# A change to a kernel

A Trainium2 kernel in raw Bass. Each change is traced through the code before it is run; then its result is given, and at the end why.

## The inputs

From the reference program:

~~~python
D_MODEL = 1024
BATCH = 1
SEQ = 1024
DEPTH = 1
HEAD_DIM = 64
Q_BLOCK = 128
CONV_WIDTH = 3
CONV_CH = 256
DSA_HEADS = 4
IDX_HEADS = 4
IDX_DIM = 64
DSA_TOPK_MAX = 256
FOX_HEADS = 4
SWA_HEADS = 4
SWA_KV_HEADS = 2
WINDOW = 128
N_BRANCH = 4
BRANCH_WIDTH = 256
D_FF = -(-8 * D_MODEL // (3 * 256)) * 256
RMS_EPS = 1e-6
N_MOD = 6
IN_SIZES = (
    CONV_CH, CONV_CH, CONV_CH,
    DSA_HEADS * HEAD_DIM, HEAD_DIM, HEAD_DIM,
    IDX_HEADS * IDX_DIM, IDX_DIM, IDX_HEADS,
    FOX_HEADS * HEAD_DIM, FOX_HEADS * HEAD_DIM, FOX_HEADS * HEAD_DIM, FOX_HEADS,
    SWA_HEADS * HEAD_DIM, SWA_KV_HEADS * HEAD_DIM, SWA_KV_HEADS * HEAD_DIM,
    N_BRANCH * D_MODEL,
)
IN_WIDTH = sum(IN_SIZES)
kernel_name = "hybrid_gated_parallel_mixers"
_drawn_inputs = setup_inputs
def setup_inputs(seed: int = 0) -> dict:
    key = jax.random.key(seed)
    ks = jax.random.split(key, 16)
    nrm = lambda k, shape, s: jax.random.normal(k, shape, jnp.float32) * s
    return {
        "x": nrm(ks[0], (BATCH, SEQ, D_MODEL), 1.0),
        "c": nrm(ks[1], (BATCH, D_MODEL), 1.0),
        "w_ada": nrm(ks[2], (DEPTH, D_MODEL, N_MOD * D_MODEL), 0.5 * D_MODEL ** -0.5),
        "b_ada": nrm(ks[3], (DEPTH, N_MOD * D_MODEL), 0.02),
        "norm_g": 1.0 + nrm(ks[4], (DEPTH, 4, D_MODEL), 0.05),
        "w_in": nrm(ks[5], (DEPTH, D_MODEL, IN_WIDTH), D_MODEL ** -0.5),
        "conv_w": nrm(ks[6], (DEPTH, CONV_WIDTH, CONV_CH), CONV_WIDTH ** -0.5),
        "fox_bias": 2.0 + nrm(ks[7], (DEPTH, FOX_HEADS), 0.5),
        "swa_sinks": nrm(ks[8], (DEPTH, SWA_HEADS), 0.5),
        "w_branch": nrm(ks[9], (DEPTH, N_BRANCH, BRANCH_WIDTH, D_MODEL), BRANCH_WIDTH ** -0.5),
        "w_o": nrm(ks[10], (DEPTH, D_MODEL, D_MODEL), D_MODEL ** -0.5),
        "w_gate": nrm(ks[11], (DEPTH, D_MODEL, D_FF), D_MODEL ** -0.5),
        "w_up": nrm(ks[12], (DEPTH, D_MODEL, D_FF), D_MODEL ** -0.5),
        "w_down": nrm(ks[13], (DEPTH, D_FF, D_MODEL), D_FF ** -0.5),
    }
def setup_inputs(seed=0):
    import zlib
    import numpy as np
    out = dict(_drawn_inputs(seed))
    spreads = {}
    factors = {'fox_bias': 2.905, 'swa_sinks': 8.0}
    for name, (base, spread) in spreads.items():
        noise = np.random.default_rng([zlib.crc32(name.encode()), seed]).standard_normal(out[name].shape)
        drawn = base * np.exp(spread * noise) if base else spread * noise
        out[name] = __import__('jax').numpy.asarray(drawn.astype(out[name].dtype))
    for name, factor in factors.items():
        out[name] = (out[name] * factor).astype(out[name].dtype)
    return out
~~~

## The kernel

This version passes the check below. Parts that the changes do not touch are left out, as marked.

~~~python
from contextlib import ExitStack, contextmanager
import concourse.bass as bass
from concourse import mybir
F32 = mybir.dt.float32
F32R = mybir.dt.float32r
BF16 = mybir.dt.bfloat16
ALU = mybir.AluOpType
ACT = mybir.ActivationFunctionType
P = 128
D = 1024
L = 1024
KT = D // P
TT = L // P
HALF = 512
HD = 64
HEADS = 4
BW = 256
BT = BW // P
FF = -(-8 * D // (3 * 256)) * 256
FT = FF // P
FG = FT // 2
# ... lines 22 to 29 left out
VN = 456
T_IDX, T_CONV, T_FOX, T_SWA, T_AFS = 0, 3, 9, 13, 16
T_DSA = T_AFS + 3 * KT
T_GD = T_DSA + 2
# ... lines 34 to 41 stand in the diff
FFN_FIRST = (0, 1, 3, 5, 2, 4)
ADA_LATE = [(chunk, k) for k in range(KT) for chunk in (2, 3, 4)] + [(2, KT)] + [(5, k) for k in range(KT + 1)]
# ... lines 44 to 48 left out
class Order:
    def __init__(self, eng, sem):
        self.eng, self.sem, self.base, self.k = eng, sem, 0, 0
    def mark(self, ins):
        ins.then_inc(self.sem, 1)
        self.k += 1
    def wait(self):
        self.eng.wait_ge(self.sem, self.base + self.k)
    def then_wait(self, ins):
        self.mark(ins)
        self.wait()
    @contextmanager
    def loop(self, n, per):
        start = self.base + self.k
        with self.eng.Fori(0, n) as i:
            self.base, self.k = start + i * per, 0
            yield i
            assert self.k == per, (self.k, per)
        self.base, self.k = start + n * per, 0
def build(nc, x, w_z, w_v, w_gates, w_o, w_ffn, w_ada, cols, rows, per_head, consts, window_bias, distance, out):
    with ExitStack() as ctx:
        def sb(name, shape, dt=F32):
            return ctx.enter_context(nc.sbuf_tensor(name, shape, dt))
# ... lines 72 to 84 stand in the diff
        col_pack = sb("col_pack", [P, 62])
# ... lines 86 to 102 left out
        lf = sb("lf", [P, 3, TT * HEADS])
# ... lines 104 to 114 stand in the diff
        conv_w = col_pack[:, 56:62].rearrange("p (c k) -> p c k", c=2)
        fox_b, sinks = head_pack[:, 0:4], head_pack[:, 4:8]
        h_hi, h_lo = h_t[:, 0], h_t[:, 1]
# ... lines 118 to 124 left out
        sc_at, at = {}, TT * VN
# ... lines 126 to 132 left out
        x1 = region_b[:, :].rearrange("p (t n) -> p t n", t=8)
# ... lines 134 to 140 left out
        act2 = [sig, prj]
        def y_hi(buf):
            return y_t[:, buf, 0]
        def y_lo(buf):
            return y_t[:, buf, 1]
# ... lines 146 to 162 left out
        fox_keys = [(stacks[T_FOX + 2 + i][1], (stacks[T_FOX + 2 + i][2][0], odd_lo[:, :])) for i in range(2)]
# ... lines 164 to 169 stand in the diff
        s_pack = sem("s_pack")
# ... lines 171 to 174 left out
        s_raw = [sem("s_raw0"), sem("s_raw1")]
        s_rawv = [sem("s_rawv0"), sem("s_rawv1")]
        s_w_hi = sem("s_w_hi")
        s_w_lo = sem("s_w_lo")
# ... lines 179 to 189 left out
        s_h = sem("s_h")
        s_v = sem("s_v")
        s_vn = sem("s_vn")
        s_z = sem("s_z")
# ... lines 194 to 218 left out
        s_t = sem("s_t")
# ... lines 220 to 237 left out
        s_x1 = sem("s_x1")
        s_silu2 = sem("s_silu2")
# ... lines 240 to 245 stand in the diff
        s_yroot = sem("s_yroot")
# ... lines 247 to 251 left out
        fox_units = [("fox", b, 2 * pair + j) for pair in range(2) for b in reversed(range(TT)) for j in range(2)]
# ... lines 253 to 255 left out
        def group_of(u):
            kind, b, h = units[u]
# ... lines 258 to 303 left out
        def _(sp):
# ... lines 305 to 312 left out
            def tile_load(T, src, i=0, step=0):
                if T >= 2:
                    sp.wait_ge(s_w_lo, T - 1 + i * step)
                sp.dma_start(raw[:, T % 2, 0:src.shape[-1]], src).then_inc(s_raw[T % 2], 16)
# ... lines 317 to 357 left out
            sp.wait_ge(s_spill, 16 * KT)
            for dt in range(KT):
                sp.dma_start(z[:, dt], mix_dram[:, dt, :]).then_inc(s_refill, 16)
            for row in range(2):
                sp.dma_start(g_row[row], rows[2 + row:3 + row, :].partition_broadcast(P)).then_inc(s_rows, 16)
            for k in range(KT):
# ... lines 364 to 366 left out
                tile_load(T, w_gates[3 * KT + T - T_GD] if T < T_WO else w_o[T - T_WO])
            for T in range(T_WO + 2, T_FFN):
                tile_load(T, w_o[T - T_WO])
            sp.wait_ge(s_mod, 4)
            sp.wait_ge(s_g_row, 2)
# ... lines 372 to 391 stand in the diff
                    c = slice(half * HALF, (half + 1) * HALF)
                    mm = product(o, w_t[:, slot, 0, w], w_t[:, slot, 1, w], m_hi[:, k, c], m_lo[:, k, c],
                                 k == 0, k == n - 1)
                    if read is not None:
                        mm.then_inc(read, 1)
                    if between is not None:
                        between(k)
                return mm
            def turn_x(t):
# ... lines 401 to 403 left out
                for k in range(KT):
                    mm = pe.transpose(ps[:, 2 * (t % 2) + k // 4, (k % 4) * P:(k % 4 + 1) * P],
# ... lines 406 to 671 left out
            pe.wait_ge(s_x1, 4)
# ... lines 673 to 675 left out
            pe.wait_ge(s_x1, 5)
# ... lines 677 to 679 left out
            pe.wait_ge(s_x1, 6)
# ... lines 681 to 683 left out
            second_values_read(3)
# ... lines 685 to 695 stand in the diff
                    pe.wait_ge(s_a if up else s_silu2, n - 1)
                if j >= 2:
                    hi, lo = wide_a[:, 2 * (j - 2)], wide_a[:, 2 * (j - 2) + 1]
                else:
                    hi, lo = w_t[:, (T_FFN + j) % 2, 0], w_t[:, (T_FFN + j) % 2, 1]
                c = slice(half * HALF, (half + 1) * HALF)
                for k in range(KT):
                    w = slice(k * P, (k + 1) * P)
# ... lines 704 to 728 stand in the diff
            first_half(0, 0)
            pe.wait_ge(s_x1, 8)
            norm_x1(7)
            pe.wait_ge(s_w_lo, T_FFN + 2)
            second_values_read(5)
            first_half(1, 0)
            for j in range(2, 4):
                pe.wait_ge(s_w_lo, T_FFN + j + 1)
                first_half(j, 0)
# ... lines 738 to 752 stand in the diff
            def split_hi(T, i=0, step=0, n=None):
                act.wait_ge(s_raw[T % 2], 16 * (T // 2 + 1) + i * (8 * step))
                if T >= 2:
                    act.wait_ge(s_z, 2 * (T - 1) + i * (2 * step))
                n = n or width(T)
                act.activation(w_t[:, T % 2, 0, 0:n], raw[:, T % 2, 0:n], ACT.Copy).then_inc(s_w_hi, 1)
            def z_half(T, half):
                if half == 0:
                    split_hi(T + 1)
                act.wait_ge(s_z, 2 * T + half + 1)
                if T in stacks:
                    c = slice(half * HALF, (half + 1) * HALF)
                    if T == T_FOX and half == 0:
                        act.wait_ge(s_conv, BT)
                    if T == T_FOX + 2 and half == 0:
                        act.wait_ge(s_key_out, 32)
                    for rows_, dst, _ in stack_parts(T):
                        ins = act.activation(dst[rows_, c], ps[rows_, half, :], ACT.Copy, scale=stack_scale(T))
# ... lines 771 to 791 left out
            def square_sum(src, col, squares):
                order.then_wait(act.activation(squares, src, ACT.Square, accum_out=stat[:, col:col + 1]))
            def banks(b):
                return ps[:, b:b + 2, :].rearrange("p a n -> p (a n)")
# ... lines 796 to 936 left out
            def first_split(j):
                T = T_FFN + j
# ... lines 939 to 945 stand in the diff
            def o_root(t):
                act.wait_ge(s_z, 2 * (T_WO + t + 1))
                square_sum(o_banks(t).rearrange("p a (b n) -> p a b n", b=2), TT + t, waste)
                roots(TT + t, TT + t + 1, s_oroot)
            def x1_root(t):
                act.wait_ge(s_x1, t + 1)
                square_sum(x1[:, t].rearrange("p (a b n) -> p a b n", a=2, b=2), 2 * TT + t, waste)
                roots(2 * TT + t, 2 * TT + t + 1, s_root)
            def h_values(t):
                act.wait_ge(s_ht, TT + t + 1)
                act.wait_ge(s_h, 2 * (TT + t))
                for kk in range(KT // 2, KT):
                    ins = act.activation(h_tmp[:, kk * P:(kk + 1) * P],
# ... lines 959 to 978 left out
            first_split(2)
# ... lines 980 to 1036 stand in the diff
            order = Order(pool, pool_order)
            pool.memset(eps[:, :], EPS).then_inc(s_mix, 1)
            def split_lo(T, i=0, step=0, n=None):
                n = n or width(T)
                pool.wait_ge(s_w_hi, T + 1 + i * step)
                pool.tensor_tensor(w_t[:, T % 2, 1, 0:n], raw[:, T % 2, 0:n],
                                   w_t[:, T % 2, 0, 0:n].bitcast(F32), ALU.subtract).then_inc(s_w_lo, 1)
            def h_lo_part(v):
                pool.wait_ge(s_h_hi, v + 1)
                t, kh = (v // 2) % TT, v % 2
                at = (slice(None), slice(4 * kh, 4 * kh + 4), slice(t * P, (t + 1) * P))
                pool.tensor_tensor(h_lo[at], h_tmp[:, kh * HALF:(kh + 1) * HALF].rearrange("p (k n) -> p k n", k=4),
                                   h_hi[at].bitcast(F32), ALU.subtract).then_inc(s_h, 1)
            part = vw_half[0]
# ... lines 1051 to 1136 left out
            def first_split_lo(j):
                T = T_FFN + j
# ... lines 1139 to 1148 stand in the diff
            for t in range(TT):
                h_lo_part(2 * (TT + t))
# ... lines 1151 to 1190 stand in the diff
        @block.vector
        def _(dve):
            order = Order(dve, dve_order)
            dve.wait_ge(s_pack, 48)
            dve.tensor_copy(ident_b[:, :], ident)
            order.mark(dve.tensor_copy(tri_b[:, :], tri))
            def ada(n, k, dst):
                dve.wait_ge(s_ada[n % 3], 16 * (n // 3 + 1))
                src, s = ada_raw[n % 3], silu_c[:, k:k + 1] if k < KT else 1.0 / P
                if k == 0:
                    ins = dve.tensor_scalar(dst, src, s, None, ALU.mult)
                else:
                    dve.wait_ge(s_ada_used, n - (2 if 2 * KT <= n < ADA_G1 else 0))
                    ins = dve.scalar_tensor_tensor(dst, src, s, dst, ALU.mult, ALU.add)
# ... lines 1205 to 1467 left out
            def second_norm(t):
                dve.wait_ge(s_root, TT + t + 1)
                c = 2 * TT + t
                order.then_wait(dve.reciprocal(rstd[:, c:c + 1], root[:, c:c + 1]))
# ... lines 1472 to 1477 left out
            for t, turned in ((3, (0,)), (4, (1, 2)), (5, (3,)), (6, (4,)), (7, (5,))):
                residual(t)
                for u in turned:
                    h_values(TT + u, 2)
# ... lines 1482 to 1511 stand in the diff
                ffn_group(i, False)
# ... lines 1513 to 1518 stand in the diff
    import numpy as np
# ... lines 1520 to 1539 left out
    at = [sum(sizes[:i]) for i in range(len(sizes))]
# ... lines 1541 to 1564 left out
        gate, up = ([tile(w, span(f * P)) for f in (2 * i, 2 * i + 1)] for w in (w_gate, w_up))
        ffn += [gate[0], up[0], down[0], gate[1], down[1], up[1]]
    w_ffn = np.stack(ffn)
# ... lines 1568 to 1590 left out
~~~

## The check

Each version is built for the chip and then run in the instruction-level simulator with its race detector on. The run must end, and the outputs must be finite and agree with the reference within bounds. A version can fail by a data race, a semaphore race, a deadlock, NaN or inf, wrong values, a read of memory that it has not written, or a refusal by the build. The simulator fills memory that was never written with NaN and refuses most reads of bytes that still belong to an earlier tile. The race detector takes semaphore waits and drains, with what follows from them, as order. Queue order serves between TensorE's matmuls and transposes, except in the row-tile case below; on another engine it does not order a compute instruction's write after an earlier compute instruction's read, whatever the distance. It also counts as data races, when nothing orders them, two engines on one PSUM bank and 32-partition quadrant, reads included; two matmuls from different row tiles of one tiling mode into one bank and quadrant; and two Pool instructions in which different Q7 cores both read or both write the same 16 partitions, the cores being counted from each operand's start partition. A wait on an engine's compute instruction covers its earlier compute instructions. Most reads of SBUF or PSUM bytes last written under another tensor's name are refused, padding included.

## Change 1, to the kernel above

~~~diff
--- before.py
+++ after.py
@@ -34,8 +34,11 @@
 T_WO = T_GD + KT
 T_FFN = T_WO + KT
 GT = (KT + BT) * P
-FFN_AT = (0, 1, 3, 5)
-FFN_AHEAD = ((1,), (2, 3), (4, 5), (6,))
+PIECES = (0, 3, 1, 5, 2, 4)
+SLOTS = 6
+OPERANDS, STEPS = 18, 14
+STEP_BANK = (0, 1, 2, 1, 3, 0, 3)
+STEP_NEW = (True, True, True, False, True, False, False)
 WO_BANK = (0, 2, 4, 6, 2, 0, 4, 6)
 NORM_BANK = (0, 4, 6, 2, 0, 2, 4, 6)
 WO_TOGETHER = 3
@@ -72,13 +75,17 @@
         def sem(name):
             return ctx.enter_context(nc.semaphore(name))
         h_t = sb("h_t", [P, 2, KT, L], F32R)
+        w_t_at = nc.sbuf_base
+        h_t_at = w_t_at - 2 * KT * L * 4
         w_t = sb("w_t", [P, 2, 2, GT], F32R)
         y_t_at = nc.sbuf_base
         y_t = sb("y_t", [P, 2, 2, BT, L], F32R)
         raw = sb("raw", [P, 2, GT])
         region_a_at = nc.sbuf_base
         region_a = sb("region_a", [P, 8 * L])
+        region_b_at = nc.sbuf_base
         region_b = sb("region_b", [P, 8 * L])
+        region_c_at = nc.sbuf_base
         region_c = sb("region_c", [P, 2 * L])
         region_d_at = nc.sbuf_base
         region_d = sb("region_d", [P, L])
@@ -104,11 +111,17 @@
         stack_a = nc.alloc_sbuf_tensor_at("stack_a", [P, 4, L], F32R, offset=region_a_at)
         odd_lo = nc.alloc_sbuf_tensor_at("odd_lo", [P, L], F32R, offset=region_d_at)
         wide_a = nc.alloc_sbuf_tensor_at("wide_a", [P, 8, L], F32R, offset=region_a_at)
+        wide_b = nc.alloc_sbuf_tensor_at("wide_b", [P, 4, 4, HALF], F32R, offset=region_b_at)
+        slot_c = nc.alloc_sbuf_tensor_at("slot_c", [P, L], F32R, offset=region_c_at)
+        h_f = nc.alloc_sbuf_tensor_at("h_f", [P, 2, KT, L], F32, offset=h_t_at)
+        w_f = nc.alloc_sbuf_tensor_at("w_f", [P, 4 * GT], F32, offset=w_t_at)
+        y_f = nc.alloc_sbuf_tensor_at("y_f", [P, 2, 2, BT, L], F32, offset=y_t_at)
         ya_back = nc.alloc_sbuf_tensor_at("ya_back", [P, BT, L], F32, offset=y_t_at + BT * L * 4)
         ps = ctx.enter_context(nc.psum_tensor("ps", [P, 8, HALF], F32))
         ya_dram = nc.dram_tensor("ya_dram", (P, BT, L), F32, kind="Internal").ap()
         key_dram = nc.dram_tensor("key_dram", (HD, 2, L), F32, kind="Internal").ap()
         mix_dram = nc.dram_tensor("mix_dram", (P, KT, L), F32, kind="Internal").ap()
+        x1_dram = nc.dram_tensor("x1_dram", (P, TT, D), F32, kind="Internal").ap()
         ident, tri, upper, ones, minus = (const[:, i, :] for i in range(5))
         c_col, g0_col, g2_col = col_pack[:, 0:8], col_pack[:, 8:16], col_pack[:, 16:24]
         bias_col = [col_pack[:, 24 + 8 * i:32 + 8 * i] for i in range(4)]
@@ -164,6 +177,39 @@
         stack_order = sorted(stacks)
         wo_at = [(ys[2 * k], ys[2 * k + 1]) for k in range(4)] + [(wide_a[:, 2 * k], wide_a[:, 2 * k + 1]) for k in range(4)]
         waste = w_t[:, :, :, D:GT]
+        w_flat = w_t[:, :, :, :].rearrange("p a b n -> p (a b n)")
+        slot_of = [w_flat[:, n * L:(n + 1) * L] for n in range(SLOTS - 1)] + [slot_c[:, :]]
+        slot_hi, slot_lo = [s[:, 0:HALF] for s in slot_of], [s[:, HALF:L] for s in slot_of]
+        slot_f = [w_f[:, n * L + HALF:(n + 1) * L] for n in range(SLOTS - 1)] + [region_c[:, HALF:L]]
+        raw_at = [raw[:, 0, 0:D], raw[:, 1, 0:D], region_d[:, :]]
+        def h_block(kh, half):
+            at = (slice(None), slice(4 * kh, 4 * kh + 4), slice(half * HALF, (half + 1) * HALF))
+            return (h_hi[at], h_lo[at]), (h_hi[at].bitcast(F32), h_lo[at].bitcast(F32))
+        (b11, b11_f), (b12, b12_f), (b21, b21_f), (b22, b22_f) = (h_block(kh, half) for kh in (0, 1) for half in (0, 1))
+        wide_f = region_b[:, :].rearrange("p (a c n) -> p a c n", a=4, c=4)
+        t1, t2 = (wide_b[:, 0], wide_b[:, 1]), (wide_b[:, 2], wide_b[:, 3])
+        t1_f, t2_f = (wide_f[:, 0], wide_f[:, 1]), (wide_f[:, 2], wide_f[:, 3])
+        t3, t3_f = b12, tuple(h_f[:, a, 0:4, HALF:L] for a in range(2))
+        t4, t4_f = (tuple(y[:, 1, a].rearrange("p b (c n) -> p (b c) n", c=2) for a in range(2)) for y in (y_t, y_f))
+        step_moving = (b11, t2, t4, t3, t1, b21, b22)
+        act_hi, act_lo = y_f[:, 0, 0], y_f[:, 0, 1]
+        def quarter(a, f, half):
+            return a[:, f, half * HALF:(half + 1) * HALF]
+        LATE = ((1, 0), (1, 1), (0, 0), (0, 1))
+        PAIR = ((0, 1), (2, 0))
+        def operand(n):
+            if n >= 14:
+                return raw_at[1 + (n - 14) % 2][:, (n - 14) // 2 * HALF:(n - 14) // 2 * HALF + HALF]
+            g, s = n // 7, n % 7
+            a, b = PAIR[g]
+            if s == 1:
+                return slot_f[n % SLOTS]
+            src = raw_at[b if s in (2, 4) else a]
+            return src[:, HALF:L] if s in (2, 5, 6) else src[:, 0:HALF]
+        def count(i, per, k, ahead=0):
+            return i * per + (per * (ahead - 1) + k)
+        def made(i, n, ahead=0):
+            return count(i, OPERANDS, 4 + n + 1, ahead)
         rows_of = [slice(0, HD), slice(HD, P)]
         def lo_halves(T):
             return 2 * sum(t < T for t in stack_order)
@@ -240,6 +286,25 @@
         s_a = sem("s_a")
         s_a_hi = sem("s_a_hi")
         s_a_lo = sem("s_a_lo")
+        s_x1_out = sem("s_x1_out")
+        s_x1_in = [sem("s_x1_in0"), sem("s_x1_in1")]
+        s_piece = [sem(f"s_piece{n}") for n in range(3)]
+        s_slot_hi = sem("s_slot_hi")
+        s_slot_lo = sem("s_slot_lo")
+        s_combined = sem("s_combined")
+        s_step = sem("s_step")
+        s_first = sem("s_first")
+        s_u = sem("s_u")
+        s_silu3 = sem("s_silu3")
+        s_act = sem("s_act")
+        s_act_hi = sem("s_act_hi")
+        s_act_lo = sem("s_act_lo")
+        s_t1_sum = sem("s_t1_sum")
+        s_t2_sum = sem("s_t2_sum")
+        s_t3_sum = [sem("s_t3_sum_dve"), sem("s_t3_sum_pool")]
+        s_t4_sum = sem("s_t4_sum")
+        s_t_hi = {n: sem(f"s_t{n}_hi") for n in (1, 2, 3, 4)}
+        s_t_lo = {n: sem(f"s_t{n}_lo") for n in (1, 2, 3, 4)}
         s_y = sem("s_y")
         s_yf = sem("s_yf")
         s_zero = sem("s_zero")
@@ -372,20 +437,49 @@
             for t in range(TT):
                 sp.dma_start(x1[:, t], x[t * P:(t + 1) * P, :]).then_inc(s_xt[t], 16)
             for j, m in enumerate(FFN_FIRST):
+                if j == 4:
+                    for t in range(TT):
+                        sp.wait_ge(s_x1, t + 1)
+                        sp.dma_start(x1_dram[:, t, :], x1[:, t]).then_inc(s_x1_out, 16)
                 tile_load(T_FFN + j, w_ffn[m])
-            with sp.Fori(1, FG) as i:
-                for j in range(6):
-                    tile_load(T_FFN + j, w_ffn[i * 6 + j], i, 6)
+            def piece_load(i, p, ahead=0):
+                m = PIECES[p] + 6 * ahead
+                sp.dma_start(raw_at[p % 3], w_ffn[i * 6 + m]).then_inc(s_piece[p % 3], 16)
+            sp.wait_ge(s_slot_lo, 4)
+            piece_load(1, 0)
+            piece_load(1, 1)
+            sp.wait_ge(s_a_lo, 4)
+            piece_load(1, 2)
+            def group_pieces(i, last):
+                sp.wait_ge(s_slot_lo, made(i, 6))
+                piece_load(i, 3)
+                piece_load(i, 4)
+                sp.wait_ge(s_slot_lo, made(i, 13))
+                piece_load(i, 5)
+                if last:
+                    return
+                piece_load(i, 0, 1)
+                sp.wait_ge(s_slot_lo, made(i, 16))
+                piece_load(i, 1, 1)
+                sp.wait_ge(s_slot_lo, made(i, 17))
+                piece_load(i, 2, 1)
+            with sp.Fori(1, FG - 1) as i:
+                group_pieces(i, False)
+            group_pieces(FG - 1, True)
+            for j, step in ((1, 9), (0, 12)):
+                sp.wait_ge(s_step, count(FG - 1, STEPS, step))
+                for t in range(4 * j, 4 * j + 4):
+                    sp.dma_start(x1[:, t], x1_dram[:, t, :]).then_inc(s_x1_in[j], 16)
             for t in range(TT):
                 sp.wait_ge(s_final, t + 1)
                 sp.dma_start(out[t * P:(t + 1) * P, :], x1[:, t]).then_inc(s_out, 16)
             sp.wait_ge(s_out, 16 * TT)
         @block.tensor
         def _(pe):
-            def product(o, a_hi, a_lo, m_hi, m_lo, first, last):
-                pe.matmul(o, a_hi, m_hi, start=first, stop=False)
-                pe.matmul(o, a_hi, m_lo, start=False, stop=False)
-                return pe.matmul(o, a_lo, m_hi, start=False, stop=last)
+            def product(o, a_hi, a_lo, m_hi, m_lo, first, last, more=False):
+                pe.matmul(o, a_hi, m_hi, start=first, stop=False, skip_group_check=more)
+                pe.matmul(o, a_hi, m_lo, start=False, stop=False, skip_group_check=more)
+                return pe.matmul(o, a_lo, m_hi, start=False, stop=last, skip_group_check=more)
             def tile_half(o, slot, half, k0=0, n=KT, m_hi=h_hi, m_lo=h_lo, read=None, between=None):
                 for k in range(n):
                     w = slice((k0 + k) * P, (k0 + k + 1) * P)
@@ -685,11 +779,6 @@
             norm_x1(5)
             pe.wait_ge(s_x1, 7)
             norm_x1(6)
-            def ffn_half(i, j, half):
-                f, up = j // 2, j % 2
-                if f:
-                    pe.wait_ge(s_a if up else s_silu2, i * 4 + (half + 1))
-                tile_half(ps[:, 2 * up + half, :], (T_FFN + j) % 2, half).then_inc(s_z, 1)
             def first_half(j, half):
                 up, n = j % 2, 2 * half + j // 2
                 if half:
@@ -704,25 +793,60 @@
                     mm = product(ps[:, 2 * up + n % 2, :], hi[:, w], lo[:, w], h_hi[:, k, c], h_lo[:, k, c],
                                  k == 0, k == KT - 1)
                 mm.then_inc(s_z, 1)
-            def ffn_weights(i, j):
-                pe.wait_ge(s_w_lo, i * 6 + (T_FFN + FFN_AT[j] + 1))
-            def ffn_down(i, first=False):
+            def down_product(bank, t, c):
+                tok = slice(t * P, (t + 1) * P)
+                for f in range(2):
+                    n = (14 + 2 * c + f) % SLOTS
+                    mm = product(ps[:, bank, :], y_t[:, 0, 0, f, tok], y_t[:, 0, 1, f, tok], slot_hi[n], slot_lo[n],
+                                 f == 0, f == 1)
+                mm.then_inc(s_y, 1)
+            def first_down():
                 for q in range(2 * TT):
-                    t, c = q // 2, q % 2
+                    c, t = q // TT, q % TT
+                    if t == 0:
+                        pe.wait_ge(s_a_lo, 2)
+                        pe.wait_ge(s_slot_lo, 2 + 2 * c)
+                    if t == TT // 2:
+                        pe.wait_ge(s_a_lo, 4)
+                    if q >= 4:
+                        pe.wait_ge(s_yf, q - 3)
+                    down_product(4 + q % 4, t, c)
+            def step(i, g, s):
+                n = 7 * g + s
+                pe.wait_ge(s_slot_lo, made(i, n))
+                if g == 0 and STEP_NEW[s]:
+                    pe.wait_ge(s_yf, count(i, 2 * TT, 2 * TT + STEP_BANK[s] - 3))
+                if s == 3:
+                    pe.wait_ge(s_u, count(i, 10, 5 * g + 1))
+                if s == 5:
+                    pe.wait_ge(s_first, count(i, 2, g + 1))
+                if s == 6:
+                    pe.wait_ge(s_u, count(i, 10, 5 * g + 4))
+                if s in (1, 2, 3, 4):
+                    T = (2, 4, 3, 1)[s - 1]
+                    pe.wait_ge(s_t_lo[T], 2 if T == 3 else 1)
+                m_hi, m_lo = step_moving[s]
+                hi, lo, new = slot_hi[n % SLOTS], slot_lo[n % SLOTS], STEP_NEW[s]
+                for k in range(KT // 2):
+                    w = slice(k * P, (k + 1) * P)
+                    mm = product(ps[:, 4 * g + STEP_BANK[s], :], hi[:, w], lo[:, w], m_hi[:, k], m_lo[:, k],
+                                 new and k == 0, k == KT // 2 - 1, not new)
+                mm.then_inc(s_step, 1)
+            def ffn_group(i, last):
+                for g in range(2):
+                    for s in range(7):
+                        step(i, g, s)
+                for q in range(2 * TT):
+                    c, t = (q % 2, q // 2) if last else (q // TT, q % TT)
                     if q == 0:
-                        pe.wait_ge(s_a_lo, 2 if first else i * 4 + 3)
-                    if q == TT:
-                        pe.wait_ge(s_a_lo, 4 if first else i * 4 + 4)
-                    if not first:
+                        pe.wait_ge(s_act_lo, count(i, 4, 3))
+                    if t == TT // 2:
+                        pe.wait_ge(s_act_lo, count(i, 4, 4))
+                    if (q < 2 if last else t == 0):
+                        pe.wait_ge(s_slot_lo, made(i, 15 + 2 * c))
+                    if q >= 4:
                         pe.wait_ge(s_yf, i * 16 + (q - 3))
-                    elif q >= 4:
-                        pe.wait_ge(s_yf, q - 3)
-                    for f in range(2):
-                        tok = slice(t * P, (t + 1) * P)
-                        cc = slice(c * HALF, (c + 1) * HALF)
-                        mm = product(ps[:, 4 + q % 4, :], y_t[:, 0, 0, f, tok], y_t[:, 0, 1, f, tok],
-                                     y_t[:, 1, 0, f, cc], y_t[:, 1, 1, f, cc], f == 0, f == 1)
-                    mm.then_inc(s_y, 1)
+                    down_product(q % 4, t, c)
             pe.wait_ge(s_w_lo, T_FFN + 1)
             second_values_read(4)
             pe.wait_ge(s_h, 3 * TT)
@@ -738,15 +862,11 @@
             pe.wait_ge(s_h, 4 * TT)
             for j in range(4):
                 first_half(j, 1)
-            pe.wait_ge(s_w_lo, T_FFN + 6)
             second_values_read(7)
-            ffn_down(0, True)
-            with pe.Fori(1, FG) as i:
-                for j in range(4):
-                    ffn_weights(i, j)
-                    for half in range(2):
-                        ffn_half(i, j, half)
-                ffn_down(i)
+            first_down()
+            with pe.Fori(1, FG - 1) as i:
+                ffn_group(i, False)
+            ffn_group(FG - 1, True)
         @block.scalar
         def _(act):
             order = Order(act, act_order)
@@ -939,7 +1059,7 @@
                 act.wait_ge(s_raw[T % 2], 16 * (T // 2 + 1))
                 if j >= 2:
                     act.wait_ge(s_z, 2 * T_FFN)
-                dst = w_t[:, T % 2, 0, 0:D] if j < 2 else wide_a[:, 2 * (j - 2)] if j < 4 else y_hi(1)[:, j - 4, :]
+                dst = w_t[:, T % 2, 0, 0:D] if j < 2 else wide_a[:, 2 * (j - 2)]
                 act.activation(dst, raw[:, T % 2, 0:D], ACT.Copy).then_inc(s_w_hi, 1)
             first_split(0)
             first_split(1)
@@ -980,57 +1100,113 @@
             second_h(6)
             first_split(3)
             second_h(7)
+            def slot_free(i, n, ahead=0):
+                if isinstance(i, int) and i + ahead == 1 and n < 2:
+                    act.wait_ge(s_z, 2 * T_FFN + 6)
+                elif n < 2:
+                    act.wait_ge(s_step, count(i, STEPS, STEPS - 1 + n, ahead - 1))
+                elif n < 4:
+                    act.wait_ge(s_y, count(i, 2 * TT, 2 * TT + TT, ahead - 1))
+                elif n < SLOTS:
+                    act.wait_ge(s_y, count(i, 2 * TT, 2 * TT + 2 * TT, ahead - 1))
+                else:
+                    act.wait_ge(s_step, count(i, STEPS, n - SLOTS + 1, ahead))
+            def slot_split(i, n, ahead=0):
+                slot_free(i, n, ahead)
+                if n in (0, 2):
+                    act.wait_ge(s_piece[n // 2], count(i, 32, 16, ahead))
+                if n in (7, 9):
+                    act.wait_ge(s_piece[2 if n == 7 else 0], count(i, 32, 16 if n == 7 else 32, ahead))
+                if n in (14, 15):
+                    act.wait_ge(s_piece[n - 13], count(i, 32, 32, ahead))
+                if n < 14 and n % 7 in (1, 3, 4, 6):
+                    act.wait_ge(s_combined, count(i, 10, n // 7 * 5 + {1: 2, 3: 1, 4: 3, 6: 5}[n % 7], ahead))
+                act.activation(slot_hi[n % SLOTS], operand(n), ACT.Copy).then_inc(s_slot_hi, 1)
+            def first_term(i, g):
+                act.wait_ge(s_step, count(i, STEPS, 7 * g + 1))
+                act.activation(quarter(act_lo if g else act_hi, 1, 0), ps[:, 4 * g, :], ACT.Copy).then_inc(s_first, 1)
+            def silu(i, v):
+                f, half = LATE[v]
+                at = quarter(act_hi, f, half)
+                if (f, half) == (0, 0):
+                    act.wait_ge(s_step, count(i, STEPS, 6))
+                    act.activation(at, ps[:, 0, :], ACT.Silu).then_inc(s_silu3, 1)
+                else:
+                    act.wait_ge(s_u, count(i, 10, {0: 3, 1: 4, 3: 5}[v]))
+                    act.activation(at, at, ACT.Silu).then_inc(s_silu3, 1)
+            def a_hi(i, v):
+                act.wait_ge(s_act, count(i, 4, v + 1))
+                act.activation(quarter(y_hi(0), *LATE[v]), quarter(act_lo, *LATE[v]), ACT.Copy).then_inc(s_act_hi, 1)
             def ffn_group(i, last):
-                def split(m):
-                    T = T_FFN + m
-                    act.wait_ge(s_raw[T % 2], 16 * (T // 2 + 1) + i * 48)
-                    if m in (2, 4):
-                        dst = y_hi(1)[:, m // 2 - 1, :]
-                    else:
-                        j = {0: 0, 1: 1, 3: 2, 5: 3, 6: 4}[m]
-                        act.wait_ge(s_z, i * 8 + (2 * (T_FFN + j) - 2))
-                        dst = w_t[:, (T_FFN + j) % 2, 0, 0:D]
-                    act.activation(dst, raw[:, T % 2, 0:D], ACT.Copy).then_inc(s_w_hi, 1)
-                for j in range(4):
-                    for m in FFN_AHEAD[j]:
-                        if m < 6 or not last:
-                            split(m)
-                    f, up = j // 2, j % 2
-                    for half in range(2):
-                        n = 2 * f + half
-                        c = slice(half * HALF, (half + 1) * HALF)
-                        if up:
-                            act.wait_ge(s_a, i * 4 + (n + 1))
-                            act.activation(y_hi(0)[:, f, c], act2[half], ACT.Copy).then_inc(s_a_hi, 1)
-                        else:
-                            act.wait_ge(s_z, i * 8 + (2 * (T_FFN + j) + half + 1))
-                            if n == 0:
-                                act.wait_ge(s_h, 4 * TT)
-                            if f:
-                                act.wait_ge(s_a_lo, i * 4 + (half + 1))
-                            act.activation(act2[half], ps[:, half, :], ACT.Silu).then_inc(s_silu2, 1)
-            for n in range(4):
+                first_term(i, 0)
+                for n in (6, 7, 8, 9):
+                    slot_split(i, n)
+                silu(i, 0)
+                slot_split(i, 10)
+                silu(i, 1)
+                silu(i, 2)
+                slot_split(i, 11)
+                slot_split(i, 12)
+                silu(i, 3)
+                first_term(i, 1)
+                for n in (13, 14, 15, 16):
+                    slot_split(i, n)
+                a_hi(i, 0)
+                slot_split(i, 17)
+                a_hi(i, 1)
+                if not last:
+                    slot_split(i, 0, 1)
+                a_hi(i, 2)
+                a_hi(i, 3)
+                if not last:
+                    for n in range(1, SLOTS):
+                        slot_split(i, n, 1)
+            def first_silu(n):
                 act.wait_ge(s_z, 2 * T_FFN + 2 * n + 1)
                 if n == 0:
                     act.wait_ge(s_h, 4 * TT)
                 if n >= 2:
                     act.wait_ge(s_a_lo, n - 1)
                 act.activation(act2[n % 2], ps[:, n % 2, :], ACT.Silu).then_inc(s_silu2, 1)
-                if n < 2:
-                    first_split(4 + n)
-                if n == 3:
-                    T = T_FFN + 6
-                    act.wait_ge(s_raw[T % 2], 16 * (T // 2 + 1))
-                    act.activation(w_t[:, T % 2, 0, 0:D], raw[:, T % 2, 0:D], ACT.Copy).then_inc(s_w_hi, 1)
+            def first_a_hi(n):
                 act.wait_ge(s_a, n + 1)
                 act.activation(y_hi(0)[:, n % 2, n // 2 * HALF:(n // 2 + 1) * HALF], act2[n % 2],
                                ACT.Copy).then_inc(s_a_hi, 1)
+            def first_down_split(n):
+                c, f = (n - 14) // 2, n % 2
+                T = T_FFN + 4 + f
+                act.wait_ge(s_raw[T % 2], 16 * (T // 2 + 1))
+                act.wait_ge(s_z, 2 * T_FFN + 6)
+                if n == 17:
+                    act.wait_ge(s_x1, TT)
+                act.activation(slot_hi[n % SLOTS], raw[:, T % 2, c * HALF:(c + 1) * HALF], ACT.Copy) \
+                   .then_inc(s_slot_hi, 1)
+            def t_hi(T, s, k=slice(0, 4)):
+                act.wait_ge(s, 1)
+                hi, lo = {1: t1, 2: t2, 3: t3, 4: t4}[T][0], {1: t1_f, 2: t2_f, 3: t3_f, 4: t4_f}[T][1]
+                act.activation(hi[:, k], lo[:, k], ACT.Copy).then_inc(s_t_hi[T], 1)
+            for n in range(3):
+                first_silu(n)
+                first_a_hi(n)
+            for n in range(14, 18):
+                first_down_split(n)
+            t_hi(2, s_t2_sum)
+            first_silu(3)
+            t_hi(1, s_t1_sum)
+            first_a_hi(3)
+            t_hi(4, s_t4_sum)
+            slot_split(1, 0)
+            t_hi(3, s_t3_sum[0], slice(0, 2))
+            slot_split(1, 1)
+            t_hi(3, s_t3_sum[1], slice(2, 4))
+            for n in range(2, SLOTS):
+                slot_split(1, n)
             with act.Fori(1, FG - 1) as i:
                 ffn_group(i, False)
             ffn_group(FG - 1, True)
             for t in range(TT):
                 act.wait_ge(s_yf, 16 * (FG - 1) + 2 * (t + 1))
-                square_sum(z[:, t], t, banks(0))
+                square_sum(z[:, t], t, banks(4))
                 roots(t, t + 1, s_yroot)
         @block.gpsimd
         def _(pool):
@@ -1139,10 +1315,8 @@
                 pool.wait_ge(s_w_hi, T + 1)
                 if j < 2:
                     hi, lo = w_t[:, T % 2, 0, 0:D], w_t[:, T % 2, 1, 0:D]
-                elif j < 4:
+                else:
                     hi, lo = wide_a[:, 2 * (j - 2)], wide_a[:, 2 * (j - 2) + 1]
-                else:
-                    hi, lo = y_hi(1)[:, j - 4, :], y_lo(1)[:, j - 4, :]
                 pool.tensor_tensor(lo, raw[:, T % 2, 0:D], hi.bitcast(F32), ALU.subtract).then_inc(s_w_lo, 1)
             first_split_lo(0)
             first_split_lo(1)
@@ -1151,40 +1325,101 @@
                 h_lo_part(2 * (TT + t) + 1)
                 if t in (5, 6):
                     first_split_lo(t - 3)
-            for n in range(4):
-                if n < 2:
-                    first_split_lo(4 + n)
+            def slot_free(i, n, ahead=0):
+                if isinstance(i, int) and i + ahead == 1 and n < 2:
+                    pool.wait_ge(s_z, 2 * T_FFN + 6)
+                elif n < 2:
+                    pool.wait_ge(s_step, count(i, STEPS, STEPS - 1 + n, ahead - 1))
+                elif n < 4:
+                    pool.wait_ge(s_y, count(i, 2 * TT, 2 * TT + TT, ahead - 1))
+                elif n < SLOTS:
+                    pool.wait_ge(s_y, count(i, 2 * TT, 2 * TT + 2 * TT, ahead - 1))
+                else:
+                    pool.wait_ge(s_step, count(i, STEPS, n - SLOTS + 1, ahead))
+            def slot_rest(i, n, ahead=0):
+                pool.wait_ge(s_slot_hi, made(i, n, ahead))
+                pool.tensor_tensor(slot_lo[n % SLOTS], operand(n), slot_hi[n % SLOTS].bitcast(F32),
+                                   ALU.subtract).then_inc(s_slot_lo, 1)
+            def combine(i, g, k, ahead=0):
+                a, b = (raw_at[p] for p in PAIR[g])
+                low, high = slice(0, HALF), slice(HALF, L)
+                n0 = 7 * g
+                if k == 1:
+                    pool.wait_ge(s_slot_lo, made(i, n0, ahead))
+                    pool.wait_ge(s_piece[PAIR[g][1]], count(i, 32, 32 if g else 16, ahead))
+                    ins = pool.tensor_tensor(a[:, low], a[:, low], b[:, low], ALU.subtract)
+                elif k == 2:
+                    slot_free(i, n0 + 1, ahead)
+                    pool.wait_ge(s_combined, count(i, 10, 5 * g + 1, ahead))
+                    ins = pool.tensor_tensor(slot_f[(n0 + 1) % SLOTS], b[:, high], a[:, low], ALU.subtract)
+                elif k == 3:
+                    pool.wait_ge(s_combined, count(i, 10, 5 * g + 1, ahead))
+                    ins = pool.tensor_tensor(b[:, low], b[:, low], b[:, high], ALU.add)
+                elif k == 4:
+                    pool.wait_ge(s_slot_lo, made(i, n0 + 5, ahead))
+                    ins = pool.tensor_tensor(a[:, high], a[:, high], b[:, high], ALU.subtract)
+                else:
+                    pool.wait_ge(s_combined, count(i, 10, 5 * g + 4, ahead))
+                    ins = pool.tensor_tensor(a[:, high], a[:, high], a[:, low], ALU.add)
+                ins.then_inc(s_combined, 1)
+            def next_operands(i, ahead, upto=SLOTS):
+                slot_rest(i, 0, ahead)
+                for k in (1, 2, 3):
+                    combine(i, 0, k, ahead)
+                for n in range(1, SLOTS):
+                    slot_rest(i, n, ahead)
+                for k in (4, 5):
+                    combine(i, 0, k, ahead)
+            def ffn_group(i, last):
+                slot_rest(i, 6)
+                slot_rest(i, 7)
+                for k in (1, 2, 3):
+                    combine(i, 1, k)
+                for n in range(8, 13):
+                    slot_rest(i, n)
+                for k in (4, 5):
+                    combine(i, 1, k)
+                for n in range(13, OPERANDS):
+                    slot_rest(i, n)
+                if not last:
+                    next_operands(i, 1)
+            def first_a_lo(n):
                 c = slice(n // 2 * HALF, (n // 2 + 1) * HALF)
                 pool.wait_ge(s_a_hi, n + 1)
                 pool.tensor_tensor(y_lo(0)[:, n % 2, c], act2[n % 2], y_hi(0)[:, n % 2, c].bitcast(F32),
                                    ALU.subtract).then_inc(s_a_lo, 1)
-            T = T_FFN + 6
-            pool.wait_ge(s_w_hi, T + 1)
-            pool.tensor_tensor(w_t[:, T % 2, 1, 0:D], raw[:, T % 2, 0:D], w_t[:, T % 2, 0, 0:D].bitcast(F32),
-                               ALU.subtract).then_inc(s_w_lo, 1)
-            def ffn_group(i, last):
-                def split(m):
-                    T = T_FFN + m
-                    pool.wait_ge(s_w_hi, i * 6 + (T + 1))
-                    if m in (2, 4):
-                        hi, lo = y_hi(1)[:, m // 2 - 1, :], y_lo(1)[:, m // 2 - 1, :]
-                    else:
-                        slot = (T_FFN + {0: 0, 1: 1, 3: 2, 5: 3, 6: 4}[m]) % 2
-                        hi, lo = w_t[:, slot, 0, 0:D], w_t[:, slot, 1, 0:D]
-                    pool.tensor_tensor(lo, raw[:, T % 2, 0:D], hi.bitcast(F32), ALU.subtract).then_inc(s_w_lo, 1)
-                for j in range(4):
-                    for m in FFN_AHEAD[j]:
-                        if m < 6 or not last:
-                            split(m)
-                    for half in range(2) if j in (1, 3) else ():
-                        f = j // 2
-                        c = slice(half * HALF, (half + 1) * HALF)
-                        pool.wait_ge(s_a_hi, i * 4 + (2 * f + half + 1))
-                        pool.tensor_tensor(y_lo(0)[:, f, c], act2[half], y_hi(0)[:, f, c].bitcast(F32),
-                                           ALU.subtract).then_inc(s_a_lo, 1)
+            for n in range(3):
+                first_a_lo(n)
+            for n in range(14, 18):
+                c, f = (n - 14) // 2, n % 2
+                pool.wait_ge(s_slot_hi, n - 13)
+                pool.tensor_tensor(slot_lo[n % SLOTS], raw[:, (T_FFN + 4 + f) % 2, c * HALF:(c + 1) * HALF],
+                                   slot_hi[n % SLOTS].bitcast(F32), ALU.subtract).then_inc(s_slot_lo, 1)
+            pool.wait_ge(s_t2_sum, 1)
+            pool.wait_ge(s_t_hi[1], 1)
+            pool.tensor_tensor(t1[1], t1_f[1], t1[0].bitcast(F32), ALU.subtract).then_inc(s_t_lo[1], 1)
+            first_a_lo(3)
+            k = slice(2, 4)
+            pool.wait_ge(s_z, 2 * T_FFN + 8)
+            for a in range(2):
+                order.mark(pool.tensor_tensor(t3_f[a][:, k], b22_f[a][:, k], b12_f[a][:, k], ALU.subtract))
+            order.wait()
+            pool.tensor_tensor(t3_f[1][:, k], t3_f[1][:, k], t3_f[0][:, k], ALU.add).then_inc(s_t3_sum[1], 1)
+            slot_rest(1, 0)
+            for n in (1, 2, 3):
+                combine(1, 0, n)
+            slot_rest(1, 1)
+            pool.wait_ge(s_t_hi[3], 2)
+            pool.tensor_tensor(t3[1][:, k], t3_f[1][:, k], t3[0][:, k].bitcast(F32), ALU.subtract).then_inc(s_t_lo[3], 1)
+            for n in range(2, SLOTS):
+                slot_rest(1, n)
+            for n in (4, 5):
+                combine(1, 0, n)
             with pool.Fori(1, FG - 1) as i:
                 ffn_group(i, False)
             ffn_group(FG - 1, True)
+            for j in range(2):
+                pool.wait_ge(s_x1_in[j], 64)
             for t in range(TT - 1):
                 pool.wait_ge(s_y_norm, t + 1)
                 pool.tensor_tensor(x1[:, t], x1[:, t], z[:, t], ALU.add).then_inc(s_final, 1)
@@ -1482,30 +1717,135 @@
                 second_norm(t)
             h_values(TT + 6, 2)
             h_values(TT + 7, 2)
-            for n in range(4):
+            def first_product(n):
                 dve.wait_ge(s_silu2, n + 1)
                 dve.wait_ge(s_z, 2 * T_FFN + 2 * n + 2)
                 dve.tensor_tensor(act2[n % 2], ps[:, 2 + n % 2, :], act2[n % 2], ALU.mult).then_inc(s_a, 1)
+            two = [slice(0, 2), slice(2, 4)]
+            def part(pair, k):
+                return pair[0][:, k], pair[1][:, k]
+            def t1_sum():
+                dve.wait_ge(s_h, 4 * TT)
+                dve.wait_ge(s_x1_out, 16 * TT)
+                for k in two:
+                    (o_hi, o_lo), (p_hi, p_lo), (q_hi, q_lo) = (part(a, k) for a in (t1_f, b12_f, b11_f))
+                    dve.tensor_tensor(o_lo, p_hi, q_hi, ALU.subtract)
+                    order.then_wait(dve.tensor_tensor(o_hi, p_lo, q_lo, ALU.subtract))
+                    ins = dve.tensor_tensor(o_lo, o_lo, o_hi, ALU.add)
+                    if k is two[0]:
+                        order.mark(ins)
+                ins.then_inc(s_t1_sum, 1)
+                order.wait()
+                dve.wait_ge(s_t1_sum, 1)
+            def t2_sum():
+                for k in two:
+                    (_, o_lo), (p_hi, p_lo), (_, q_lo) = (part(a, k) for a in (t2_f, b22_f, t1_f))
+                    order.then_wait(dve.tensor_tensor(o_lo, p_hi, q_lo, ALU.subtract))
+                    ins = dve.tensor_tensor(o_lo, o_lo, p_lo, ALU.add)
+                    if k is two[0]:
+                        order.mark(ins)
+                ins.then_inc(s_t2_sum, 1)
+                order.wait()
+                dve.wait_ge(s_t2_sum, 1)
+            def t4_sum():
+                for k in two:
+                    (_, o_lo), (p_hi, p_lo), (_, q_lo) = (part(a, k) for a in (t4_f, b21_f, t2_f))
+                    order.then_wait(dve.tensor_tensor(o_lo, p_hi, q_lo, ALU.subtract))
+                    ins = dve.tensor_tensor(o_lo, o_lo, p_lo, ALU.add)
+                    if k is two[0]:
+                        order.mark(ins)
+                ins.then_inc(s_t4_sum, 1)
+            def t_rest(T, n, k=slice(0, 4)):
+                dve.wait_ge(s_t_hi[T], n)
+                (hi, lo), before = {2: t2, 3: t3, 4: t4}[T], {2: t2_f, 3: t3_f, 4: t4_f}[T][1]
+                dve.tensor_tensor(lo[:, k], before[:, k], hi[:, k].bitcast(F32), ALU.subtract) \
+                   .then_inc(s_t_lo[T], 1)
+            def first_out(q):
+                c, t = q // TT, q % TT
+                dve.wait_ge(s_y, q + 1)
+                dve.tensor_copy(z[:, t, c * HALF:(c + 1) * HALF], ps[:, 4 + q % 4, :]).then_inc(s_yf, 1)
+            first_product(0)
+            t1_sum()
+            first_product(1)
+            t2_sum()
+            first_product(2)
+            t4_sum()
+            dve.wait_ge(s_t4_sum, 1)
+            t_rest(2, 1)
+            first_product(3)
+            dve.wait_ge(s_z, 2 * T_FFN + 8)
+            (o_hi, o_lo), (p_hi, p_lo), (q_hi, q_lo) = (part(a, two[0]) for a in (t3_f, b22_f, b12_f))
+            dve.tensor_tensor(o_hi, p_hi, q_hi, ALU.subtract)
+            order.then_wait(dve.tensor_tensor(o_lo, p_lo, q_lo, ALU.subtract))
+            dve.tensor_tensor(o_lo, o_lo, o_hi, ALU.add).then_inc(s_t3_sum[0], 1)
             for q in range(2 * TT):
-                dve.wait_ge(s_y, q + 1)
-                dve.tensor_copy(z[:, q // 2, q % 2 * HALF:(q % 2 + 1) * HALF], ps[:, 4 + q % 4, :]).then_inc(s_yf, 1)
+                first_out(q)
+                if q == 2:
+                    t_rest(4, 1)
+                if q == 6:
+                    t_rest(3, 1, two[0])
             def y_norm(t):
                 dve.wait_ge(s_yroot, t + 1)
                 order.then_wait(dve.reciprocal(rstd[:, t:t + 1], root[:, t:t + 1]))
                 dve.scalar_tensor_tensor(z[:, t], z[:, t], rstd[:, t:t + 1], g_row[1], ALU.mult, ALU.mult) \
                    .then_inc(s_y_norm, 1)
+            def sums(i, g, s):
+                base, o = 5 * g, act_lo if g else act_hi
+                first, upper, both, other = (quarter(o, f, half) for f, half in ((1, 0), (0, 1), (1, 1), (1, 0)))
+                def ready(k):
+                    dve.wait_ge(s_step, count(i, STEPS, 7 * g + k))
+                def done(k):
+                    dve.wait_ge(s_u, count(i, 10, base + k))
+                def add(dst, src, bank):
+                    dve.tensor_tensor(dst, ps[:, 4 * g + bank, :], src, ALU.add).then_inc(s_u, 1)
+                ready(s)
+                if s == 2:
+                    dve.wait_ge(s_first, count(i, 2, g + 1))
+                    add(upper, first, 1)
+                elif s == 4:
+                    add(both, first, 1)
+                    done(2)
+                    add(other, both, 2)
+                elif s == 5:
+                    done(3)
+                    add(both, both, 3)
+                else:
+                    done(1)
+                    add(upper, upper, 3)
+            def product(i, v):
+                f, half = LATE[v]
+                at = quarter(act_lo, f, half)
+                dve.wait_ge(s_silu3, count(i, 4, v + 1))
+                if v == 2:
+                    dve.wait_ge(s_step, count(i, STEPS, 13))
+                    src = ps[:, 4, :]
+                else:
+                    dve.wait_ge(s_u, count(i, 10, 5 + {0: 3, 1: 4, 3: 5}[v]))
+                    src = at
+                dve.tensor_tensor(at, src, quarter(act_hi, f, half), ALU.mult).then_inc(s_act, 1)
+            def a_rest(i, v):
+                dve.wait_ge(s_act_hi, count(i, 4, v + 1))
+                dve.tensor_tensor(quarter(y_lo(0), *LATE[v]), quarter(act_lo, *LATE[v]),
+                                  quarter(y_hi(0), *LATE[v]).bitcast(F32), ALU.subtract).then_inc(s_act_lo, 1)
             def ffn_group(i, last):
-                for f in range(2):
-                    for half in range(2):
-                        n = 2 * f + half
-                        dve.wait_ge(s_silu2, i * 4 + (n + 1))
-                        dve.wait_ge(s_z, i * 8 + (2 * (T_FFN + 2 * f + 1) + half + 1))
-                        dve.tensor_tensor(act2[half], ps[:, 2 + half, :], act2[half], ALU.mult).then_inc(s_a, 1)
+                for s in (2, 4, 5, 7):
+                    sums(i, 0, s)
+                sums(i, 1, 2)
+                sums(i, 1, 4)
+                product(i, 0)
+                sums(i, 1, 5)
+                product(i, 1)
+                product(i, 2)
+                for v in range(3):
+                    a_rest(i, v)
+                sums(i, 1, 7)
+                product(i, 3)
+                a_rest(i, 3)
                 for q in range(2 * TT):
-                    t, c = q // 2, q % 2
+                    c, t = (q % 2, q // 2) if last else (q // TT, q % TT)
                     dst = z[:, t, c * HALF:(c + 1) * HALF]
                     dve.wait_ge(s_y, i * 16 + (q + 1))
-                    dve.tensor_tensor(dst, ps[:, 4 + q % 4, :], dst, ALU.add).then_inc(s_yf, 1)
+                    dve.tensor_tensor(dst, ps[:, q % 4, :], dst, ALU.add).then_inc(s_yf, 1)
                     if last and c and t >= 1:
                         y_norm(t - 1)
             with dve.Fori(1, FG - 1) as i:
@@ -1513,6 +1853,7 @@
             ffn_group(FG - 1, True)
             y_norm(TT - 1)
             dve.wait_ge(s_y_norm, TT)
+            dve.wait_ge(s_x1_in[1], 64)
             dve.wait_ge(s_final, TT - 1)
             dve.tensor_tensor(x1[:, TT - 1], x1[:, TT - 1], z[:, TT - 1], ALU.add).then_inc(s_final, 1)
 def _host():
~~~

### Trace

1. Hunks in order.
- Constants: `PIECES`, `SLOTS`, `OPERANDS`, `STEPS`, `STEP_BANK`, `STEP_NEW` replace `FFN_AT` and `FFN_AHEAD`.
- Allocations: overlays `wide_b`, `slot_c`, `h_f`, `w_f`, `y_f`, plus DRAM `x1_dram`.
- Views: six slots (five in `w_t`, one in `region_c`), three raw buffers, blocks `b11` to `b22`, `t1` to `t4`, helpers.
- Semaphores: about 34 new.
- SP: spills x1, streams pieces, reloads x1.
- PE: seven half-size products per matrix, in banks 0-3 and 4-7; the down product moves to banks 0-3.
- ACT, Pool, DVE: slot splits, weight combinations, T sums, PSUM sums, silu, product, and squares into banks 4-5.

2. Is the algebra right? Call piece a (A11, A12) and piece b (A21, A22). `combine` gives a.low=A11-A21=S3; slot 1 = A22-S3 = A21+A22-A11 = S2; b.low=A21+A22=S1; a.high=A12-A22+S3=S4. The operands are A11, S2, A22, S3, S1, A12, S4, against b11, t2, t4, t3, t1, b21, b22. T1=B12-B11, T2=B22-T1, T3=B22-B12, and `t4_sum` gives B21-T2, the negated T4. Bank 0 ends as A11B11+A12B21=C11. Bank 1 is P6, later P6+P7; bank 2 is -A22·T4; bank 3 is P5, later P5+P3. `sums` gives upper=P1+P6, both=P1+P6+P7, other=both+bank 2=C21, both+=P5=C22, upper+=P5+P3=C12. Every sign fits.

3. Does accumulation survive the mid-group reads? Steps 3, 5 and 6 have `STEP_NEW` False, so start stays False on bits set by steps 1, 0 and 4 in distinct banks. The Trainium skill's PSUM page says a matmul without first_mm adds where the bit is set, and allows a synchronised read of a partial sum. Step 3 waits `s_u` 5g+1, step 5 waits `s_first`, and step 6 waits `s_u` 5g+4 (the bank 3 read). Increments of `s_u` are 1 at s=2, 2 and 3 at s=4, 4 at s=5, 5 at s=7. The three waits match them.

4. Do banks collide across groups? New g=0 steps wait `s_yf` 16(i-1)+13+bank; for i=1, bank 0 needs 13, which is q=12, and bank 3 needs 16. Group 0 down used banks 4-7; g=1 follows the wait for 16. `first_half` banks 0-3 are covered by `s_a_lo` 4. Down q=0 on bank 0 waits `s_act_lo` 3, which follows silu 2 and product 2. DVE's bank 7 read may overlap down, a different bank. Final squares in banks 4-5 follow the last `s_yf`. Closed.

5. Slot reuse. Operand n sits in slot n%6, and 18 operands keep the phase. n=6 waits one step, n=17 waits 12. With ahead 1, n=0 waits 14(i-1)+13 (step 12 used slot 0), n=2,3 wait `s_y` 16i+8 (column half 0), n=4,5 wait 16i+16. For group 1: `s_y` 8 and 16, and slots 0,1 wait `s_z` +6, after both `first_half(1, *)`. Slots 2-4 in `first_down_split` have the same wait. `made(1, 0)`=5 follows the four initial increments.

6. Raw buffers. Piece 3 overwrites raw 0 after made 6 (S4 split, combine 4 and 5 past); piece 4 overwrites raw 1 likewise; piece 5 and next piece 0 follow made 13; next pieces 1 and 2 follow 16 and 17. Each piece semaphore has two DMAs per group, the second issued only after the first was consumed, so no partial counts mix. Waits of 16 and 32 match pieces 0/3, 1/4, 2/5. `w_ffn` indices 0,3 / 1,5 / 2,4 are gate, up, down as `kernel` stacks them.

7. Can a name refusal occur? S2 is written through `w_f` and read through `w_f`, then `slot_lo` is written under `w_t` before PE reads. t1 and t2 are summed in `region_b` and rewritten under `wide_b`; t3 is summed in `h_f` from `h_t` sources and rewritten as `h_t`; t4 and the activations go `y_f` then `y_t`. Does Pool destroy t1's sum before `t2_sum` reads it? `pool.wait_ge(s_t2_sum, 1)` precedes it. t2 low is rewritten after `s_t4_sum`. `h_t_at` subtracts 65536, the exact bytes of `h_t`, allocated immediately before.

8. In-place hazards. t3 overwrites b12 after `s_z` +8, the last `first_half`. In `sums`, `add(other, both)` follows `done(2)`, and the next write of both follows `done(3)`. Product 0 waits 8, product 1 waits 9, product 3 waits 10. `a_hi` overwrites act_hi after `s_act`. `first_term` overwrites y after step 0 of its group; matmuls complete in order, so the preceding down reads are finished. z's read-modify-write is ordered because steps waited `s_yf` and DVE waited `s_step`.

9. x1. SP spills after `s_x1`; `t1_sum` waits 128 on `s_x1_out`. Reload of t=4..7 (t2's bytes) waits step 9, step index 8 being the last t2 use; t=0..3 waits 12, index 11 using t1. DRAM read-after-write is ordered through DVE's `s_x1_out` wait, then `s_t_lo`, then `s_step`. Pool waits both reloads, DVE that of t=4..7.

10. Deadlock? Startup: DVE's `t1_sum` needs only spills and `s_h`; ACT's third silu gets `s_a_lo` 1; down splits 14-17 get `s_z` +6; Pool reaches slot_lo 4, releasing pieces; `slot_split(1, 1)` waits combine 2, issued by Pool after `slot_rest(1, 0)`. `t_rest(3, 1)` at q=6 needs ACT past slot 0, which does not need `s_y`. Steady: ACT n=13 waits combined 10, which Pool makes after slot 12; a_hi 2 sits behind next slot 0, which needs step 13 and piece 0 after made 13. The last trip i=9 prepares group 10, and FG=11. No cycle appears.

11. `region_c` and `region_d` owners stand in left-out lines. The waits `s_x1` TT before slot 17 and `s_a_lo` 4 before piece 2 fit gain-row and `act2` occupants, but the printed lines do not settle it.

12. No fault follows from the printed code. The riskiest access is the in-place rewrite of b12 as t3, closed by the `s_z` +8 waits on DVE and Pool. The residual risk lies in the unseen owners of the regions. The forecast is a pass.

Verdict before the run: it passes the check (chance of passing: 82 in 100).

### Result

The version passed the check. It also gave the right result on a Trainium2 chip.

## Why change 1 passed

A near version read memory that it had not written, or went out of bounds:

~~~text
RuntimeError: Attempt to read data for sbuf tensor h_f_54 (id: 38) accessed memory that's potentially conflicting with
  - h_t (line 74, 
~~~

From that version to this one:

~~~diff
--- before.py
+++ after.py
@@ -185,10 +185,10 @@
         def h_block(kh, half):
             at = (slice(None), slice(4 * kh, 4 * kh + 4), slice(half * HALF, (half + 1) * HALF))
-            return (h_hi[at], h_lo[at]), (h_f[:, 0][at], h_f[:, 1][at])
+            return (h_hi[at], h_lo[at]), (h_hi[at].bitcast(F32), h_lo[at].bitcast(F32))
         (b11, b11_f), (b12, b12_f), (b21, b21_f), (b22, b22_f) = (h_block(kh, half) for kh in (0, 1) for half in (0, 1))
         wide_f = region_b[:, :].rearrange("p (a c n) -> p a c n", a=4, c=4)
         t1, t2 = (wide_b[:, 0], wide_b[:, 1]), (wide_b[:, 2], wide_b[:, 3])
         t1_f, t2_f = (wide_f[:, 0], wide_f[:, 1]), (wide_f[:, 2], wide_f[:, 3])
-        t3, t3_f = b12, b12_f
+        t3, t3_f = b12, tuple(h_f[:, a, 0:4, HALF:L] for a in range(2))
         t4, t4_f = (tuple(y[:, 1, a].rearrange("p b (c n) -> p (b c) n", c=2) for a in range(2)) for y in (y_t, y_f))
         step_moving = (b11, t2, t4, t3, t1, b21, b22)
@@ -1398,5 +1398,5 @@
             pool.wait_ge(s_t2_sum, 1)
             pool.wait_ge(s_t_hi[1], 1)
-            pool.tensor_tensor(t1[1], t1_f[1], t1_f[0], ALU.subtract).then_inc(s_t_lo[1], 1)
+            pool.tensor_tensor(t1[1], t1_f[1], t1[0].bitcast(F32), ALU.subtract).then_inc(s_t_lo[1], 1)
             first_a_lo(3)
             k = slice(2, 4)
@@ -1411,5 +1411,5 @@
             slot_rest(1, 1)
             pool.wait_ge(s_t_hi[3], 2)
-            pool.tensor_tensor(t3[1][:, k], t3_f[1][:, k], t3_f[0][:, k], ALU.subtract).then_inc(s_t_lo[3], 1)
+            pool.tensor_tensor(t3[1][:, k], t3_f[1][:, k], t3[0][:, k].bitcast(F32), ALU.subtract).then_inc(s_t_lo[3], 1)
             for n in range(2, SLOTS):
                 slot_rest(1, n)
@@ -1758,6 +1758,6 @@
             def t_rest(T, n, k=slice(0, 4)):
                 dve.wait_ge(s_t_hi[T], n)
-                lo, (hi_f, lo_f) = {2: t2, 3: t3, 4: t4}[T][1], {2: t2_f, 3: t3_f, 4: t4_f}[T]
-                dve.tensor_tensor(lo[:, k], lo_f[:, k], hi_f[:, k], ALU.subtract) \
+                (hi, lo), before = {2: t2, 3: t3, 4: t4}[T], {2: t2_f, 3: t3_f, 4: t4_f}[T][1]
+                dve.tensor_tensor(lo[:, k], before[:, k], hi[:, k].bitcast(F32), ALU.subtract) \
                    .then_inc(s_t_lo[T], 1)
             def first_out(q):
@@ -1775,7 +1775,7 @@
             first_product(3)
             dve.wait_ge(s_z, 2 * T_FFN + 8)
-            (o_hi, o_lo), (p_hi, p_lo) = (part(a, two[0]) for a in (t3_f, b22_f))
-            dve.tensor_tensor(o_hi, p_hi, o_hi, ALU.subtract)
-            order.then_wait(dve.tensor_tensor(o_lo, p_lo, o_lo, ALU.subtract))
+            (o_hi, o_lo), (p_hi, p_lo), (q_hi, q_lo) = (part(a, two[0]) for a in (t3_f, b22_f, b12_f))
+            dve.tensor_tensor(o_hi, p_hi, q_hi, ALU.subtract)
+            order.then_wait(dve.tensor_tensor(o_lo, p_lo, q_lo, ALU.subtract))
             dve.tensor_tensor(o_lo, o_lo, o_hi, ALU.add).then_inc(s_t3_sum[0], 1)
             for q in range(2 * TT):
@@ -1826,6 +1826,6 @@
             def a_rest(i, v):
                 dve.wait_ge(s_act_hi, count(i, 4, v + 1))
-                dve.tensor_tensor(quarter(y_lo(0), *LATE[v]), quarter(act_lo, *LATE[v]), quarter(act_hi, *LATE[v]),
-                                  ALU.subtract).then_inc(s_act_lo, 1)
+                dve.tensor_tensor(quarter(y_lo(0), *LATE[v]), quarter(act_lo, *LATE[v]),
+                                  quarter(y_hi(0), *LATE[v]).bitcast(F32), ALU.subtract).then_inc(s_act_lo, 1)
             def ffn_group(i, last):
                 for s in (2, 4, 5, 7):
~~~

The easiest break is a read of overlaid bytes under the wrong tensor's name. The rule comes from the check's text and the near version's message: most reads of bytes last written under another name are refused. `h_t` is written by the normalisation, and `h_f` covers the same addresses. The near version's `h_block` built `b11_f` to `b22_f` from `h_f`, so a T-sum read `h_f` where `h_t` was the last writer. Likely this was the first read in `t1_sum`; the cut message gives no instruction.

This version takes the sources as `h_hi[at].bitcast(F32), h_lo[at].bitcast(F32)`, which keeps the name `h_t`. `h_f` serves only as `t3_f`, whose two halves are written before `o_lo, o_lo, o_hi` reads them. The T3 sum therefore reads `q_hi, q_lo` from `b12_f` and writes `o_hi, o_lo`. The same rule governs the residuals. After ACT rewrites the high half as `t1`, `t2`, `t3`, `t4` or `y_hi(0)`, the subtraction reads that name with a bitcast, and the sum under its F32 name. Those residual reads in the near version were not run past the first refusal.

Ordering of the in-place T3 is kept by `wait_ge(s_z, 2 * T_FFN + 8)` on both DVE and Pool, after the last `first_half`. The simulator run and the separate chip run both gave right results.

The trace in hindsight. The forecast was right. Step 7 decided it: it traced "from h_t sources", the property the near version lacked, though without quoting the bitcasts. Step 1 is false in "about 34 new": the semaphore hunk adds 29. Step 4 is false in "Final squares in banks 4-5 follow the last `s_yf`": ACT waits `16 * (FG - 1) + 2 * (t + 1)`, so the squares of tile 0 follow the second `s_yf` of the last group, while down products still run. They are safe because those products use banks 0-3 and the last reads of banks 4-5 come before them. The other numbers recount correctly, such as `made(1, 0)` = 5, 65536 bytes for `h_t`, `s_y` 8 and 16, and i=9 with FG=11. Step 11 rested on left-out lines and guessed the occupants of `region_c` and `region_d`; the pass settles that doubt for the checked run.

To carry over. When an overlay gives the same bytes a second name and dtype, check for every read which name wrote those bytes last, separately for sources, in-place sums and rewritten high halves; a bitcast keeps the writer's name, an alias does not.
